# A change to a kernel

A Trainium2 kernel in raw Bass. Each change is traced through the code before it is run; then its result is given, and at the end why.

## The inputs

From the reference program:

~~~python
D_MODEL = 1024
BATCH = 1
SEQ = 256
DEPTH = 1
MEM_LEN = 256
HEAD_DIM = 64
N_HEADS = D_MODEL // HEAD_DIM
N_KV_GROUPS = 4
HEADS_PER_GROUP = N_HEADS // N_KV_GROUPS
CMP_BLOCK = 32
CMP_STRIDE = 16
SEL_BLOCK = 64
SEL_TOP_N = 16
WINDOW = 512
Q_BLOCK = 128
SEL_Q_CHUNK = 16
CONV_CH = D_MODEL
CONV_WIDTH = 31
X_HEADS = 4
X_HEAD_DIM = D_MODEL // X_HEADS
D_FF = int(math.ceil(8 * D_MODEL / 3 / 256)) * 256
REL_BUCKETS = 32
REL_MAX_DIST = 128
EPS = 1e-6
SPLIT_SIZES = (
    2 * CONV_CH,
    N_HEADS * HEAD_DIM,
    N_KV_GROUPS * HEAD_DIM,
    N_KV_GROUPS * HEAD_DIM,
    N_KV_GROUPS * HEAD_DIM,
    N_KV_GROUPS * HEAD_DIM,
    N_KV_GROUPS * HEAD_DIM,
    N_KV_GROUPS * HEAD_DIM,
    3 * N_HEADS,
    D_MODEL,
    D_MODEL,
)
N_IN = sum(SPLIT_SIZES)
SPLIT_POINTS = tuple(int(v) for v in np.cumsum(SPLIT_SIZES)[:-1])
D_MIX = D_MODEL
D_A = D_MIX // 2
D_B = D_MIX - D_A
A_GROUPS = 8
A_GROUP_DIM = D_A // A_GROUPS
CHUNK = 128
B_HEADS = 8
N_KEYS = 128
def setup_inputs(seed=0):
    out = dict(first_inputs(seed))
    for name, value in second_inputs(seed + 1).items():
        if name != "x":
            out[name + "_2"] = value
    return out
def setup_inputs(seed=0):
    import zlib
    import numpy as np
    out = dict(_drawn_inputs(seed))
    spreads = {}
    factors = {'norm_mix_g': 3.104,
     'conv_ln_g': 2.726,
     'norm_x_g': 6.649,
     'ln_v_g_2': 10.55,
     'ln_v_b_2': 9.861,
     'b_spatial_2': 10.412,
     'out_norm_a_g_2': 10.774,
     'out_norm_b_g_2': 10.305,
     'norm2_g_2': 9.936,
     'final_norm_g_2': 8.178,
     'conv_dw_b': 3.234,
     'conv_ln_b': 4.726,
     'norm_ffn_g': 4.305}
    for name, (base, spread) in spreads.items():
        noise = np.random.default_rng([zlib.crc32(name.encode()), seed]).standard_normal(out[name].shape)
        drawn = base * np.exp(spread * noise) if base else spread * noise
        out[name] = __import__('jax').numpy.asarray(drawn.astype(out[name].dtype))
    for name, factor in factors.items():
        out[name] = (out[name] * factor).astype(out[name].dtype)
    return out
~~~

## The kernel

This version passes the check below. Parts that the changes do not touch are left out, as marked.

~~~python
from contextlib import ExitStack
import math
import numpy as np
import concourse.bass as bass
from concourse import mybir
F32 = mybir.dt.float32
F32R = mybir.dt.float32r
U32 = mybir.dt.uint32
ALU = mybir.AluOpType
ACT = mybir.ActivationFunctionType
AX = mybir.AxisListType.X
P = 128
S = 256
TT = S // P
SHIFTS = 16
D = 1024
KC = D // P
RING = 4
EPS = 1e-6
NEG = -1e30
MAX_FLOOR = -1e29
G, R, HD = 4, 4, 64
NH = G * R
CONV_W = 31
CMP_BLOCK, CMP_STRIDE = 32, 16
NCMP = (S - CMP_BLOCK) // CMP_STRIDE + 1
XH, XHD = 4, 256
FC = 22
H2, HD2 = 8, 64
PH, TOPK, NK = 8, 16, 128
NEXP = 128
EARLY = NEXP // 2
TB = 4
# ... lines 34 to 40 stand in the diff
GATE_UNITS = 16 - len(HEADS_ALONE)
PWOUT = [(0, 0), (0, 1), (0, 2), (1, 0), (0, 3), (1, 1), (0, 4), (1, 2), (0, 5), (1, 3), (0, 6), (1, 4), (0, 7), (1, 5), (1, 6), (1, 7)]
for _name, _n in STAGES:
    FIRST[_name] = UNITS
    UNITS += _n
(G_MIX, G_X, G_FFN, G_FINAL, G_NORM1, G_NORM2, CONV_B, CONV_LNG, CONV_LNB, G_OUT2, G_BOTH) = range(11)
def build(nc, stream, xT_d, memT_d, cols_d, dw_d, onehot_d, relb_d, pos_d, w1_d, w2_d, ident_d, iota_d,
          lnv_d, rope_d, wsT_d, bs_d, lc_d, skT_d, fg_d, out_d):
    ctx = ExitStack()
    with ctx:
        def sb(name, shape, dt=F32):
            return ctx.enter_context(nc.sbuf_tensor(name, shape, dt))
        def sem(name):
            return ctx.enter_context(nc.semaphore(name))
# ... lines 55 to 57 left out
        a_hi = sb("operand_hi", [P, KC, S], F32R)
        a_lo = sb("operand_lo", [P, KC, S], F32R)
# ... lines 60 to 62 left out
        ident = sb("ident", [P, P])
        ones = sb("ones_mean", [P, P])
        std = sb("std", [P, S])
# ... lines 66 to 68 left out
        eps = sb("eps", [P, 1])
        mx = sb("row_max", [P, 2, 6])
        sums = sb("row_sum", [P, 2, 6])
        rinv = sb("row_scale", [P, 2, 6])
        def at(offset, *dims):
            n = int(np.prod(dims))
            v = arena[:, offset:offset + n]
            if len(dims) == 2:
                v = v.rearrange("p (a b) -> p a b", a=dims[0])
            elif len(dims) == 3:
                v = v.rearrange("p (a b c) -> p a b c", a=dims[0], b=dims[1])
            elif len(dims) == 4:
                v = v.rearrange("p (a b c d) -> p a b c d", a=dims[0], b=dims[1], c=dims[2])
            return v
        xT = at(0, KC, S)
# ... lines 84 to 91 left out
        bias = at(17408, NH, 384)
# ... lines 93 to 106 left out
        cols = at(32568, 11, KC)
# ... lines 108 to 116 left out
        ua, va = at(6144, TT, 512), at(7168, TT, 512)
        q2, k2, v2 = (at(8192 + 1024 * n, TT, 512) for n in range(3))
        wsT = at(11264, 8, P)
        lnv = at(12288, 2, 512)
        rope = at(13312, TT, 2, 32)
        bs = at(13440, 8)
        stat = at(13448, 32)
        qk2T = at(13824, 2, 4, S)
        lc = at(15872, TT, S)
        mix = at(16384, 2, TT, 512)
# ... lines 127 to 133 stand in the diff
        sc = at(20480, TT, 2 * PH, NK)
        cand = at(20480, TT * PH, TOPK, TOPK)
        rest = at(24576, 256)
# ... lines 137 to 155 left out
        bank = [ctx.enter_context(nc.psum_tensor(f"bank{b}", [P, 512], F32)) for b in range(8)]
        bias_d = nc.dram_tensor("bias_rows", [NH, SHIFTS, 512], F32, kind="Internal")
# ... lines 158 to 160 left out
        unit_done = sem("unit_done")
        bank_free = [sem(f"bank_free{b}") for b in range(8)]
        act_seq, dve_seq, pool_seq = sem("act_seq"), sem("dve_seq"), sem("pool_seq")
        consts_in, const2_in, lnv_in = sem("consts_in"), sem("const2_in"), sem("lnv_in")
# ... lines 165 to 169 left out
        col_sum = sem("col_sum")
# ... lines 171 to 175 left out
        opnd_hi = sem("opnd_hi")
# ... lines 177 to 214 left out
        stat_ready = sem("stat_ready")
        stat_std = sem("stat_std")
        ln2 = sem("ln2")
        mixed = sem("mixed")
        roped = sem("roped")
        qk_t = sem("qk_t")
        s2 = sem("s2")
        s2_biased = sem("s2_biased")
        s2_exp = sem("s2_exp")
        p2t = sem("p2t")
# ... lines 225 to 230 stand in the diff
        c_exp = sem("c_exp")
        c_sub = sem("c_sub")
        tile_act = sem("tile_act")
# ... lines 234 to 242 left out
        U = FIRST
        (O_MEM, O_MIX, O_CONV, O_Y, O_X, O_XO, O_FFN, O_2, O_MIX2, O_PEER, O_EXP) = range(11)
# ... lines 245 to 247 left out
        (N_MIX, N_X, N_FFN, N_2, N_PEER) = range(5)
        SQUARED = [1 + KC * (k - 1) for k in range(6)]
        uses, filled, base = [0] * 8, {}, {}
# ... lines 251 to 254 left out
        def emptied(eng, name):
            b, n = filled[name]
            eng.wait_ge(bank_free[b], n)
        block = ctx.enter_context(nc.Block())
        @block.sync
        def _(sp):
# ... lines 261 to 278 left out
        def _(pe):
            def take(b, name=None):
                if uses[b]:
                    pe.wait_ge(bank_free[b], uses[b])
                uses[b] += 1
                if name is not None:
                    filled[name] = (b, uses[b])
            def drained(*banks):
                for b in banks:
                    pe.wait_ge(bank_free[b], uses[b])
# ... lines 289 to 296 left out
            def project_cols(u, b, name=None, first=None):
                s = u % RING
                unit(u)
                take(b, name)
                for c in range(KC):
                    c0 = slice(c * P, (c + 1) * P)
                    if first is not None:
                        chunk_ready(first, c)
                    m = three(bank[b][:, 0:S], w_hi[:, s, c0], w_lo[:, s, c0], a_hi[:, c, :], a_lo[:, c, :],
                              c == 0, c == KC - 1)
                m.then_inc(unit_done, 1)
            def project_rows(u0, b, name, first=None):
                for t in range(TT):
                    take(b + t, (name, t))
                for j in range(4):
                    row_unit(u0, j, b, first)
# ... lines 313 to 327 left out
            def operand(k):
                if k in FROM_PSUM:
                    drained(4, 5, 6, 7)
                else:
                    pe.wait_ge(opnd_ready, READY[k])
            def norm(k, b=3):
                take(b, ("norm", k))
                for c in range(KC):
                    pe.wait_ge(norm_sq, SQUARED[k] + c + 1 if k else 1)
                    m = pe.matmul(bank[b][:, 0:S], ones[:], sq[:, c, :], start=c == 0, stop=c == KC - 1)
                m.then_inc(norm_sum, 1)
            def norm_cols(k, b):
                take(b, ("cols", k))
                for c in range(KC):
                    pe.wait_ge(norm_sq, SQUARED[k] + c + 1)
                    for t in range(TT):
                        m = pe.matmul(bank[b][:, 2 * t:2 * t + 2], sq[:, c, t * P:(t + 1) * P], mean2[:, c, :],
                                      start=c == 0 and t == 0, stop=c == KC - 1, skip_group_check=True)
                m.then_inc(col_sum, 1)
# ... lines 347 to 455 left out
            def rows_out(u, n, xh, xl, name, landed_bank):
                unit(u)
                if n == 0:
                    for b in range(4):
                        take(b, (name, b))
                for c in range(KC):
                    c0 = slice(c * P, (c + 1) * P)
                    m = three(bank[c // 2][:, (c % 2) * S:(c % 2 + 1) * S], w_hi[:, u % RING, c0], w_lo[:, u % RING, c0],
                              xh, xl, n == 0 and c % 2 == 0, n == KC - 1, skip_group_check=True)
                    if n == KC - 1 and c in (1, 3, 5):
                        m.then_inc(landed_bank, 1)
                m.then_inc(unit_done, 1)
# ... lines 468 to 536 left out
            def ffn_up(u, slot, b, free, first=None):
# ... lines 538 to 546 left out
                m.then_inc(unit_done, 1)
            def ffn_down(u, slot, f, par, first=False, last=False):
                pe.wait_ge(lo_ready, u + 1)
                pe.wait_ge(hid_ready, f + 1)
                for c in range(KC):
# ... lines 552 to 557 stand in the diff
                    b = 4 + 2 * ((k + 1) % 2)
                    for n in range(2):
                        had = uses[b + n] + (1 if (k + 1) % 2 == 0 else 0) + k // 2
                        ffn_up(i * 12 + (u0 + 2 + 3 * k + n), (u0 + 2 + 3 * k + n) % RING, b + n, i * 2 + had)
                    ffn_down(i * 12 + (u0 + 4 + 3 * k), (u0 + 4 + 3 * k) % RING, i * 4 + k, k % 2, first and k == 0)
# ... lines 563 to 572 left out
            f = FC - 1
            u = u0 + 2 + 3 * (f - 1)
            for n in range(2):
                ffn_up(u + n, (u + n) % RING, 6 + n, uses[6 + n] + f // 2)
            for b in (4, 5, 6, 7):
# ... lines 578 to 588 stand in the diff
                    take(6 + half, ("qk", n, half))
                    for j in range(2):
                        c = 2 * half + j
                        for t in range(TT):
                            src = (q2, k2)[n][:, t, c * P:(c + 1) * P]
# ... lines 594 to 660 stand in the diff
                take(b, ("sk", hp))
                for t in range(TT):
                    m = pe.matmul(bank[b][:, t * NK:(t + 1) * NK], qq[:, hp, t * P:(t + 1) * P], skT[:, hp % 2, :],
                                  start=True, stop=True)
# ... lines 665 to 673 stand in the diff
                        for half in range(2):
                            b = 2 * t + half
                            take(b)
                            for j in range(4):
                                pe.matmul(bank[b][:, j * P:(j + 1) * P], xT[:, 4 * half + j, t * P:(t + 1) * P], ident[:],
                                          start=j == 0, stop=False, skip_group_check=True)
            subkey_scores(2 * PH - 1)
            def expert_up(u, slot, b, free, first=None):
# ... lines 682 to 689 left out
                m.then_inc(unit_done, 1)
# ... lines 691 to 826 left out
        def _(act):
# ... lines 828 to 833 left out
            def hi_to(n):
                for u in range(rounded[0], min(n, UNITS)):
                    hi(u, u % RING)
                rounded[0] = max(rounded[0], n)
            def after(ins):
                ins.then_inc(act_seq, 1)
                seq[0] += 1
                act.wait_ge(act_seq, seq[0])
# ... lines 842 to 853 left out
            def norm(k, b=3):
                act.wait_ge(norm_sum, k + 1)
                act.activation(std[:], bank[b][:, 0:S], ACT.Sqrt, bias=eps[:, 0:1]).then_inc(bank_free[b], 1)
            def squares(c):
                act.activation(sq[:, c, :], xT[:, c, :], ACT.Square).then_inc(norm_sq, 1)
            def residual_squares(name):
                for j in range(KC):
                    hi_to(U[name] + j + RING)
                    emptied(act, (name, j))
                    squares(j)
            def scaled_operand(k, gain):
                operand(k, lambda c: xT[:, c, :], lambda c: None, scale=lambda c: cols[:, gain, c:c + 1])
            def operand(k, source, ready, first=0, scale=None):
                hi_to(FIRST_USE[k] + RING - 1)
                act.wait_ge(unit_done, FIRST_USE[k]) if FIRST_USE[k] else None
                for c in range(KC):
                    ready(c)
                    act.activation(a_hi[:, c, :], source(c), ACT.Copy, scale=1.0 if scale is None else scale(c))\
                       .then_inc(opnd_hi, 1)
            def normed_operand(k, n):
                operand(k, lambda c: hf[:, c, :], lambda c: act.wait_ge(norm_out, KC * n + c + 1))
            def row_std(v, n):
                act.wait_ge(stat_ready, n)
                act.activation(v, v, ACT.Sqrt, bias=eps[:, 0:1]).then_inc(stat_std, 1)
# ... lines 878 to 987 left out
            def tail_operand(name, k, gain, released):
                act.wait_ge(unit_done, FIRST_USE[k] - 1)
                for c in range(KC):
                    emptied(act, (name, c // 2))
                    if c == released:
                        act.wait_ge(unit_done, FIRST_USE[k])
                    act.activation(a_hi[:, c, :], xT[:, c, :], ACT.Copy, scale=cols[:, gain, c:c + 1]).then_inc(opnd_hi, 1)
                for c in range(KC):
                    squares(c)
            tail_operand("wout", O_X, G_X, None)
            def x_exp(h):
# ... lines 999 to 1002 left out
                for t in range(TT):
                    ins = act.activation(xprob[:, s, t * S:(t + 1) * S], bank[6][:, t * S:(t + 1) * S], ACT.Exp,
                                         bias=mx[:, s, t:t + 1], accum_out=sums[:, s, t:t + 1])
# ... lines 1006 to 1011 left out
            def x_hi(h):
                for k in range(2):
# ... lines 1014 to 1016 left out
                    act.activation(dst[:, c, :], bank[(4 if h else 2) + k][:, 0:S], ACT.Copy).then_inc(opnd_hi, 1)
# ... lines 1018 to 1046 left out
            def ffn_hi(par, f):
                act.wait_ge(ffn_prod, f + 1)
                act.activation(h_hi[:, par, :], act2[:, par, :], ACT.Copy).then_inc(hid_hi, 1)
# ... lines 1050 to 1064 left out
            f = FC - 1
            u = u0 + 2 + 3 * (f - 1)
            rounded[0] = u + 3
            hi_to(u + RING)
            ffn_silu(1, n0[2] + 1 + f // 2)
# ... lines 1070 to 1080 stand in the diff
            act.activation(pcol, pcol, ACT.Sqrt).then_inc(col_std, 1)
            act.wait_ge(col_std, 4)
            def copy_scaled(name, dst, col, func=ACT.Copy):
                from_unit(U[name] + 3)
# ... lines 1085 to 1092 stand in the diff
            def rotated_copies(n):
                for half in range(2):
                    act.wait_ge(qk_t, 2 * n + half + 1)
# ... lines 1096 to 1104 stand in the diff
                for t in range(TT):
# ... lines 1106 to 1135 stand in the diff
                act.activation(sc[:, :, hp, :], bank[b][:, 0:S].rearrange("p (t k) -> p t k", t=TT), ACT.Copy)\
# ... lines 1137 to 1142 stand in the diff
            normed_operand(O_EXP, 1)
            u0 = U["expert_u"]
            def early_gelu(i, k):
                u = u0 + k
                hi(i * RING + (u + 3), (u + 3) % RING)
                act.wait_ge(unit_done, i * RING + (u + 1))
                tile = wall[:, bass.ds(i * RING + k, 1), :].rearrange("p a t -> p (a t)")
                act.activation(tile, bank[4 + k % 2][:, 0:S], ACT.Gelu_apprx_tanh).then_inc(bank_free[4 + k % 2], 1)
# ... lines 1151 to 1154 left out
            for t in range(TT):
                act.activation(pick[:, 2, t, :], pick[:, 2, t, :], ACT.Exp, scale=rcol[:, t:t + 1]).then_inc(c_exp, 1)
# ... lines 1157 to 1168 left out
            for n in range(BLOCKS):
# ... lines 1170 to 1176 left out
                act.wait_ge(unit_done, u0 + n + 1)
                if gated < S:
                    act.activation(wall[:, EARLY + n, gated:S], bank[4 + q][:, gated:S], ACT.Gelu_apprx_tanh)
                act.activation(bank[4 + q][:, 0:gated], bank[4 + q][:, 0:gated], ACT.Gelu_apprx_tanh).then_inc(tile_act, 1)
            u0 = U["expert_v"]
            def down(i, k):
                n = i * RING + k
                act.wait_ge(unit_done, n + u0)
# ... lines 1185 to 1197 left out
            for n in range(NEXP - RING, NEXP - 1):
                act.wait_ge(unit_done, u0 + n)
                hidden_hi(n + 1, (n + 1) % 2)
# ... lines 1201 to 1207 stand in the diff
            def lo(u, slot):
                dve.wait_ge(hi_ready, u + 1)
                dve.tensor_tensor(w_lo[:, slot, :], raw[:, slot, :], w_hi[:, slot, :].bitcast(F32), ALU.subtract)\
                   .then_inc(lo_ready, 1)
            def lo_to(n):
                for u in range(split_done[0], min(n, UNITS)):
                    lo(u, u % RING)
                split_done[0] = max(split_done[0], n)
            def after(ins):
                ins.then_inc(dve_seq, 1)
                seq[0] += 1
                dve.wait_ge(dve_seq, seq[0])
            def from_unit(u):
                lo_to(u + RING)
                dve.wait_ge(unit_done, u + 1)
            def rstd(b_name):
                emptied(dve, b_name)
                after(dve.reciprocal(std[:], std[:]))
# ... lines 1226 to 1230 left out
            def scaled_rest(k, gain):
                lo_to(FIRST_USE[k] + RING - 1)
                for c in range(KC):
                    dve.wait_ge(opnd_hi, KC * k + c + 1)
                    dve.scalar_tensor_tensor(a_lo[:, c, :], xT[:, c, :], cols[:, gain, c:c + 1], a_hi[:, c, :].bitcast(F32),
                                             ALU.mult, ALU.subtract).then_inc(opnd_ready, 1)
            def operand_rest(k, source):
                lo_to(FIRST_USE[k] + RING - 1)
                h0 = KC * k
                for c in range(KC):
                    dve.wait_ge(opnd_hi, h0 + c + 1)
                    dve.tensor_tensor(a_lo[:, c, :], source(c), a_hi[:, c, :].bitcast(F32), ALU.subtract)\
                       .then_inc(opnd_ready, 1)
            def residual(name):
                for j in range(KC):
                    from_unit(U[name] + j)
                    b, _ = filled[(name, j)]
                    dve.tensor_tensor(xT[:, j, :], bank[b][:, 0:S], xT[:, j, :], ALU.add).then_inc(bank_free[b], 1)
                for j in range(KC):
                    emptied(dve, (name, j))
# ... lines 1251 to 1262 left out
            def glu(j):
                dve.wait_ge(unit_done, U["uconv"] + 2 * j + 2)
                emptied(dve, ("uconv", 2 * j + 1))
                b, _ = filled[("uconv", 2 * j)]
# ... lines 1267 to 1269 left out
            def tap(n):
# ... lines 1271 to 1273 left out
                if k == 0:
                    ins = dve.tensor_scalar(cacc[:, c, :], v, w, cols[:, CONV_B, c:c + 1], ALU.mult, ALU.add)
# ... lines 1276 to 1404 left out
            def tail_rest(name, landed_bank, k, gain):
                lo_to(FIRST_USE[k] + RING - 1)
                add_bank(name, 0, landed_bank, FIRST_USE[k])
                add_bank(name, 1, landed_bank, FIRST_USE[k])
                rest_bank(name, 0, k, gain)
                add_bank(name, 2, landed_bank, FIRST_USE[k])
                rest_bank(name, 1, k, gain)
                add_bank(name, 3, landed_bank, FIRST_USE[k])
                rest_bank(name, 2, k, gain)
                rest_bank(name, 3, k, gain)
# ... lines 1415 to 1470 left out
            def ffn_pre(u, par):
                dve.wait_ge(unit_done, u + 1)
                dve.tensor_tensor(act2[:, par, :], bank[4 + 2 * par][:, 0:S], std[:], ALU.mult)\
                   .then_inc(bank_free[4 + 2 * par], 1)
            def ffn_gate(u, par, f, n):
                dve.wait_ge(unit_done, u + 2)
# ... lines 1477 to 1480 left out
                dve.tensor_tensor(act2[:, par, :], gate[:, par, :], act2[:, par, :], ALU.mult).then_inc(ffn_prod, 1)
# ... lines 1482 to 1500 left out
            f = FC - 1
            u = u0 + 2 + 3 * (f - 1)
            split_done[0] = u + 3
            lo_to(u + RING)
            ffn_pre(u, 1)
# ... lines 1506 to 1519 stand in the diff
            b, _ = filled[("cols", N_2)]
            dve.tensor_tensor(pcol, bank[6][:, 1:2 * TT:2], pcol, ALU.add).then_inc(bank_free[b], 1)
            emptied(dve, ("cols", N_2))
            dve.tensor_copy(stat[:, 28:30], pcol).then_inc(col_std, 1)
            dve.wait_ge(col_std, 2)
# ... lines 1525 to 1532 stand in the diff
                after(dve.bn_stats(stat[:, 8 + 6 * t:14 + 6 * t], va[:, t, :]))
                dve.bn_aggr(stat[:, 2 * t:2 * t + 2], stat[:, 8 + 6 * t:14 + 6 * t]).then_inc(stat_ready, 1)
            lo_to(U["q2"] + 1 + RING)
            var = stat[:, 0:4].rearrange("p (t a) -> p t a", a=2)[:, :, 1]
            dve.wait_ge(stat_std, 1)
            after(dve.reciprocal(var, var))
            for t in range(TT):
# ... lines 1540 to 1542 left out
                dve.tensor_tensor(va[:, t, :], va[:, t, :], lnv[:, 1, :], ALU.add).then_inc(ln2, 1)
                lo_to(U["q2"] + 2 + t + RING)
            dve.wait_ge(const2_in, 96)
            def rotate(name, rows, t):
# ... lines 1547 to 1551 left out
                for k, dst in enumerate((tmpA, tmpB)):
                    ins = dve.tensor_tensor(dst[:, t, :].rearrange("p (a b) -> p a b", b=32), x3,
                                            rope[:, t, k, :].unsqueeze(1).to_broadcast([P, 16, 32]), ALU.mult)
                after(ins)
                after(dve.tensor_tensor(xh[:, :, 0, :], ca[:, :, 0, :], sa[:, :, 1, :], ALU.subtract))
                ins = dve.tensor_tensor(xh[:, :, 1, :], ca[:, :, 1, :], sa[:, :, 0, :], ALU.add)
                if t == 0:
# ... lines 1559 to 1640 stand in the diff
            dve.reciprocal(rcol, rcol).then_inc(col_std, 1)
            def top16(x, values, places, spare):
                after(dve.max(values[:, 0:8], x))
# ... lines 1644 to 1669 left out
            dve.tensor_tensor(pick[:, 2, :, :].rearrange("p t (h k) -> p (t h) k", k=TOPK), cval,
                              cval[:, :, 0:1].to_broadcast([P, TT * PH, TOPK]), ALU.subtract).then_inc(c_sub, 1)
# ... lines 1672 to 1696 left out
            def build_hots(n):
# ... lines 1698 to 1700 left out
                for j in range(TB):
                    token = slice(n * TB + j, n * TB + j + 1)
                    ins = dve.tensor_scalar(row_hot[q][j], iota_k[:], routeT[:, 0, token], routeT[:, 2, token], ALU.is_equal, ALU.mult)
                ins.then_inc(hot_ready, 1)
# ... lines 1705 to 1711 left out
            def gate_tile(n):
# ... lines 1713 to 1716 left out
                dve.tensor_tensor(v, bank[4 + q][:, 0:TB * (n + 1)], v, ALU.mult).then_inc(bank_free[4 + q], 1)
            def hidden_lo(n, par):
                dve.wait_ge(ehid_hi, n + 1)
                dve.tensor_tensor(h_lo[:, par, :], wall[:, bass.ds(n, 1), :].rearrange("p a t -> p (a t)"),
                                  h_hi[:, par, :].bitcast(F32), ALU.subtract).then_inc(ehid_ready, 1)
# ... lines 1722 to 1746 left out
            dve.wait_ge(unit_done, UNITS)
            for t in range(TT):
                for half in range(2):
                    after(dve.tensor_copy(fin[:, t, half * 512:(half + 1) * 512], bank[2 * t + half][:, :]))
            dve.tensor_tensor_reduce(fsq[:, 0, :], fin[:, 0, :], fin[:, 0, :], 1.0 / D, 0.0, ALU.mult, ALU.add, sums[:, 0, 0:1])\
# ... lines 1752 to 1758 stand in the diff
                dve.scalar_tensor_tensor(fin[:, t, :], fin[:, t, :], sums[:, 0, t:t + 1], fg, ALU.mult, ALU.mult).then_inc(fin_out, 1)
def c_units(w):
    k, n = w.shape
    return w.reshape(KC, P, n // P, P).transpose(2, 1, 0, 3).reshape(n // P, P, D)
def r_units(w):
    return w.reshape(4, 2, P, 512).transpose(0, 2, 1, 3).reshape(4, P, D)
# ... lines 1765 to 1771 left out
def kernel(**inputs):
# ... lines 1773 to 1786 left out
    ffn = [fa[0], fb[0]]
# ... lines 1788 to 1791 left out
    w2i = a["w_in_2"][0]
    eu = a["expert_u_2"][0].reshape(NEXP, P, KC, P).transpose(0, 3, 2, 1).reshape(NEXP, P, D)
    ev = a["expert_v_2"][0].reshape(NEXP, P, D)
    stream = np.concatenate([
        c_units(xkv[:, :D]), r_units(xkv[:, D:D + 512]), r_units(xkv[:, D + 512:]), c_units(wkc), c_units(wvc),
# ... lines 1797 to 1804 stand in the diff
        np.concatenate([a["out_norm_a_g_2"][0], a["out_norm_b_g_2"][0]]))], axis=1)
    onehot = np.zeros((32, 512), np.float32)
    m = np.arange(S)
# ... lines 1808 to 1810 left out
    lc = np.where(seen > 0, np.log(np.maximum(seen, 1)), NEG).astype(np.float32).reshape(TT, P, S).transpose(1, 0, 2)
# ... lines 1812 to 1814 left out
    host = {
# ... lines 1816 to 1818 left out
        "ident": np.eye(P, dtype=np.float32), "iota": np.tile(np.arange(P, dtype=np.float32), (P, 1)),
# ... lines 1820 to 1832 left out
~~~

## The check

Each version is built for the chip and then run in the instruction-level simulator with its race detector on. The run must end, and the outputs must be finite and agree with the reference within bounds. A version can fail by a data race, a semaphore race, a deadlock, NaN or inf, wrong values, a read of memory that it has not written, or a refusal by the build. The simulator fills memory that was never written with NaN and refuses most reads of bytes that still belong to an earlier tile.

## Change 1, to the kernel above

~~~diff
--- before.py
+++ after.py
@@ -34,7 +34,7 @@
 BLOCKS = S // TB
 STAGES = [("xk", 8), ("xv", 8), ("kc", 2), ("vc", 2), ("uconv", 16), ("q", 8), ("ks", 2), ("kw", 2), ("gates", 1), ("v", 4),
           ("gattn", 8), ("gconv", 8), ("pwout", 16), ("xq", 8), ("xo", 8),
-          ("ffn", 3 * FC), ("va", 4), ("q2", 4), ("k2", 4), ("v2", 4), ("ua", 4), ("wout2", 8),
+          ("ffn", 3 * FC), ("va", 4), ("q2", 4), ("k2", 4), ("ua", 4), ("v2", 4), ("wout2", 8),
           ("wq2", 2 * PH), ("expert_u", NEXP), ("expert_v", NEXP)]
 FIRST, UNITS = {}, 0
 HEADS_ALONE = (5, 10, 15)
@@ -127,7 +127,8 @@
         tmpA = at(18432, TT, 512)
         tmpB = at(19456, TT, 512)
         prob2 = at(20480, 2, 512)
-        pT2 = at(21504, 2, 512)
+        pT2 = at(21504, 8, 512)
+        rinv8 = at(13480, 8, 2)
         qq = at(16384, 2 * PH, S)
         eq = at(16384, P, TOPK)
         prod = at(18432, PH, TOPK, TOPK)
@@ -225,6 +226,9 @@
         o2 = sem("o2")
         mix_ready = sem("mix_ready")
         mix_t = sem("mix_t")
+        mix_split = sem("mix_split")
+        wout2_bank = sem("wout2_bank")
+        ffn_bank = sem("ffn_bank")
         sk_s = sem("sk_s")
         routed = sem("routed")
         route_t = sem("route_t")
@@ -552,6 +556,8 @@
                     c0 = slice(c * P, (c + 1) * P)
                     m = three(bank[c // 2][:, (c % 2) * S:(c % 2 + 1) * S], w_hi[:, slot, c0], w_lo[:, slot, c0],
                               h_hi[:, par, :], h_lo[:, par, :], first and c % 2 == 0, last, skip_group_check=True)
+                    if last and c in (1, 3, 5):
+                        m.then_inc(ffn_bank, 1)
                 m.then_inc(unit_done, 1)
             def ffn_four(i, first=False):
                 for k in range(4):
@@ -578,11 +584,11 @@
                 uses[b] += FC // 2
             ffn_down(u + 2, (u + 2) % RING, f - 1, (f - 1) % 2)
             ffn_down(u + 3, (u + 3) % RING, f, f % 2, last=True)
+            project_rows(U["va"], 4, "va", O_2)
             norm_cols(N_2, 6)
-            project_rows(U["va"], 0, "va", O_2)
             norm(N_2, 7)
-            project_rows(U["q2"], 2, "q2")
-            project_rows(U["k2"], 0, "k2")
+            project_rows(U["q2"], 0, "q2")
+            project_rows(U["k2"], 2, "k2")
             def rotated_transposes(n):
                 pe.wait_ge(roped, n + 1)
                 for half in range(2):
@@ -594,67 +600,78 @@
                             m = pe.transpose(bank[6 + half][:, j * S + t * P:j * S + (t + 1) * P], src, ident[:])
                     m.then_inc(qk_t, 1)
             rotated_transposes(0)
-            project_rows(U["v2"], 4, "v2")
+            project_rows(U["ua"], 4, "ua")
             rotated_transposes(1)
-            drained(0, 1, 6, 7)
+            pe.wait_ge(ln2, TT)
+            pe.wait_ge(const2_in, 96)
+            for t in range(TT):
+                take(t, ("mixed", t))
+                for g in range(8):
+                    m = pe.matmul(bank[t][:, g * 64:(g + 1) * 64], wsT[:, g, :], va[:, t, g * 64:(g + 1) * 64], start=True, stop=True)
+                m.then_inc(mixed, 1)
+            drained(6, 7)
             def scores2(h):
-                r, c, b = slice((h % 2) * HD2, (h % 2 + 1) * HD2), h // 2, h % 2
-                take(b, ("s2", h))
+                r, c = slice((h % 2) * HD2, (h % 2 + 1) * HD2), h // 2
+                take(4, ("s2", h))
                 for t in range(TT):
-                    m = pe.matmul(bank[b][:, t * S:(t + 1) * S], qk2T[r, 0, c, t * P:(t + 1) * P], qk2T[r, 1, c, :],
+                    m = pe.matmul(bank[4][:, t * S:(t + 1) * S], qk2T[r, 0, c, t * P:(t + 1) * P], qk2T[r, 1, c, :],
                                   start=True, stop=True)
                 m.then_inc(s2, 1)
+            def transposes2(h):
+                pe.wait_ge(s2_exp, h + 1)
+                take(5, ("p2t", h))
+                for kt in range(2):
+                    for t in range(TT):
+                        m = pe.transpose(bank[5][:, kt * S + t * P:kt * S + (t + 1) * P],
+                                         prob2[:, h % 2, t * S + kt * P:t * S + (kt + 1) * P], ident[:])
+                m.then_inc(p2t, 1)
             def values2(h):
-                s = h % 2
+                b = 6 + h % 2
                 emptied(pe, ("p2t", h))
-                take(4 + s, ("o2", h))
+                if h == 0:
+                    for t in range(TT):
+                        emptied(pe, ("v2", t))
+                take(b, ("o2", h))
                 for t in range(TT):
                     for kt in range(2):
-                        m = pe.matmul(bank[4 + s][:, t * HD2:(t + 1) * HD2], pT2[:, s, kt * S + t * P:kt * S + (t + 1) * P],
+                        m = pe.matmul(bank[b][:, t * HD2:(t + 1) * HD2], pT2[:, h, kt * S + t * P:kt * S + (t + 1) * P],
                                       v2[:, kt, h * HD2:(h + 1) * HD2], start=kt == 0, stop=kt == 1)
                 m.then_inc(o2, 1)
+            def mix_transposes(half):
+                pe.wait_ge(mix_ready, TT * (half + 1))
+                for c in range(4 * half, 4 * half + 4):
+                    take(c, ("mixT", c))
+                    for t in range(TT):
+                        m = pe.transpose(bank[c][:, t * P:(t + 1) * P], mix[:, c // 4, t, (c % 4) * P:(c % 4 + 1) * P], ident[:])
+                    m.then_inc(mix_t, 1)
+            def mix_out(n):
+                pe.wait_ge(mix_split, max(n + 1, 4))
+                rows_out(U["wout2"] + n, n, a_hi[:, n, :], a_lo[:, n, :], "wout2", wout2_bank)
             scores2(0)
-            for h in range(H2):
-                s = h % 2
+            for t in range(TT):
+                take(2 + t, ("v2", t))
+            for h in range(4):
+                row_unit(U["v2"], h, 2)
+                scores2(h + 1)
+                transposes2(h)
+            values2(0)
+            values2(1)
+            scores2(5)
+            values2(2)
+            transposes2(4)
+            values2(3)
+            mix_transposes(0)
+            for h in range(5, H2):
+                mix_out(h - 5)
                 if h + 1 < H2:
                     scores2(h + 1)
-                if h == 0:
-                    for t in range(TT):
-                        take(6 + t, ("ua", t))
-                if h < 4:
-                    row_unit(U["ua"], h, 6)
-                if h == 6:
-                    pe.wait_ge(ln2, TT)
-                    pe.wait_ge(const2_in, 96)
-                    for t in range(TT):
-                        take(6 + t, ("mixed", t))
-                        for g in range(8):
-                            m = pe.matmul(bank[6 + t][:, g * 64:(g + 1) * 64], wsT[:, g, :], va[:, t, g * 64:(g + 1) * 64],
-                                          start=True, stop=True)
-                        m.then_inc(mixed, 1)
-                pe.wait_ge(s2_exp, h + 1)
-                take(2 + s, ("p2t", h))
-                for kt in range(2):
-                    for t in range(TT):
-                        m = pe.transpose(bank[2 + s][:, kt * S + t * P:kt * S + (t + 1) * P],
-                                         prob2[:, s, t * S + kt * P:t * S + (kt + 1) * P], ident[:])
-                m.then_inc(p2t, 1)
-                if h:
-                    values2(h - 1)
+                transposes2(h)
+                values2(h - 1)
             values2(H2 - 1)
-            pe.wait_ge(mix_ready, 2 * TT)
-            for c in range(KC):
-                b = 4 + cj % 4
-                cj += 1
-                take(b, ("mixT", c))
-                for t in range(TT):
-                    m = pe.transpose(bank[b][:, t * P:(t + 1) * P], mix[:, c // 4, t, (c % 4) * P:(c % 4 + 1) * P], ident[:])
-                m.then_inc(mix_t, 1)
-            operand(O_MIX2)
-            for n in range(8):
-                project_cols(U["wout2"] + n, 4 + cj % 4, ("wout2", n))
-                cj += 1
-            norm_cols(N_PEER, 6)
+            mix_out(3)
+            mix_transposes(1)
+            for n in range(4, 8):
+                mix_out(n)
             def subkey_scores(hp):
                 b = 6 + hp % 2
                 emptied(pe, ("wq2", hp))
@@ -665,9 +682,10 @@
                 m.then_inc(sk_s, 1)
             for n in range(2 * PH):
                 project_cols(U["wq2"] + n, 4 + n % 2, ("wq2", n), O_PEER if n == 0 else None)
-                if n == 0:
+                if n == 1:
+                    norm_cols(N_PEER, 6)
                     norm(N_PEER, 7)
-                else:
+                if n:
                     subkey_scores(n - 1)
                 if n == 2:
                     for t in range(TT):
@@ -1070,11 +1088,8 @@
             hi_to(u + 1 + RING)
             ffn_hi(1, f)
             hi_to(U["va"] + RING - 1)
-            for b in range(4):
-                emptied(act, ("ffn", b))
-                for c in (2 * b, 2 * b + 1):
-                    squares(c)
-            scaled_operand(O_2, G_BOTH)
+            tail_operand("ffn", O_2, G_BOTH, None)
+            hi_to(U["va"] + 3 + RING)
             pcol, pcolq = stat[:, 24:26], stat[:, 26:28]
             act.wait_ge(col_sum, 1)
             act.wait_ge(col_std, 1)
@@ -1085,8 +1100,9 @@
                 for t in range(TT):
                     b, _ = filled[(name, t)]
                     act.activation(dst[:, t, :], bank[b][:, :], func, scale=col[:, t:t + 1]).then_inc(bank_free[b], 1)
+            norm(N_2, 7)
             copy_scaled("va", va, pcol, ACT.Gelu_apprx_tanh)
-            norm(N_2, 7)
+            hi_to(U["q2"] + 1 + RING)
             row_std(stat[:, 0:4].rearrange("p (t a) -> p t a", a=2)[:, :, 1], TT)
             copy_scaled("q2", q2, pcolq)
             copy_scaled("k2", k2, pcol)
@@ -1096,9 +1112,8 @@
                     act.activation(qk2T[:, n, 2 * half:2 * half + 2, :].rearrange("p a b -> p (a b)"), bank[6 + half][:, :],
                                    ACT.Copy).then_inc(bank_free[6 + half], 1)
             rotated_copies(0)
-            copy_scaled("v2", v2, pcol)
+            copy_scaled("ua", ua, pcol, ACT.Gelu_apprx_tanh)
             rotated_copies(1)
-            hi_to(U["ua"] + RING)
             def exp2(h):
                 s = h % 2
                 act.wait_ge(s2_biased, h + 1)
@@ -1106,30 +1121,34 @@
                     v = prob2[:, s, t * S:(t + 1) * S]
                     ins = act.activation(v, v, ACT.Exp, bias=mx[:, s, t:t + 1], accum_out=sums[:, s, t:t + 1])
                 ins.then_inc(s2_exp, 1)
+            def probs_copy(h):
+                act.wait_ge(p2t, h + 1)
+                act.activation(pT2[:, h, :], bank[5][:, :], ACT.Copy).then_inc(bank_free[5], 1)
+            def mix_hi(half):
+                for c in range(4 * half, 4 * half + 4):
+                    act.wait_ge(mix_t, c + 1)
+                    act.activation(a_hi[:, c, :], bank[c][:, 0:S], ACT.Copy, scale=cols[:, G_OUT2, c:c + 1]).then_inc(opnd_hi, 1)
             exp2(0)
-            for h in range(H2):
-                s = h % 2
+            for h in range(4):
+                hi_to(U["v2"] + h + 1 + RING)
+                probs_copy(h)
+                exp2(h + 1)
+            copy_scaled("v2", v2, pcol)
+            exp2(5)
+            probs_copy(4)
+            row_std(stat[:, 4:6], TT + 1)
+            mix_hi(0)
+            for h in range(5, H2):
+                hi_to(U["wout2"] + h - 5 + 1 + RING)
                 if h + 1 < H2:
                     exp2(h + 1)
-                act.wait_ge(p2t, h + 1)
-                if h >= 2:
-                    act.wait_ge(o2, h - 1)
-                act.activation(pT2[:, s, :], bank[2 + s][:, :], ACT.Copy).then_inc(bank_free[2 + s], 1)
-                if h < 4:
-                    hi_to(U["ua"] + h + 1 + RING)
-                if h == 4:
-                    copy_scaled("ua", ua, pcol, ACT.Gelu_apprx_tanh)
-            row_std(stat[:, 4:8], TT + 1)
-            for c in range(KC):
-                act.wait_ge(mix_t, c + 1)
-                b, _ = filled[("mixT", c)]
-                act.activation(a_hi[:, c, :], bank[b][:, 0:S], ACT.Copy, scale=cols[:, G_OUT2, c:c + 1]).then_inc(opnd_hi, 1)
-            residual_squares("wout2")
-            scaled_operand(O_PEER, G_NORM2)
+                probs_copy(h)
+            row_std(stat[:, 6:8], TT + 2)
+            hi_to(U["wout2"] + 3 + 1 + RING)
+            mix_hi(1)
+            hi_to(U["wq2"] + RING - 1)
+            tail_operand("wout2", O_PEER, G_NORM2, KC - 1)
             rcol = sums[:, 1, 0:TT]
-            act.wait_ge(col_sum, 2)
-            act.activation(rcol, bank[6][:, 0:2 * TT:2], ACT.Sqrt, bias=eps[:, 0:1]).then_inc(bank_free[6], 1)
-            norm(N_PEER, 7)
             def subkey_copy(hp):
                 act.wait_ge(sk_s, hp + 1)
                 b, _ = filled[("sk", hp)]
@@ -1137,6 +1156,10 @@
                    .then_inc(bank_free[b], 1)
             for j in range(2 * PH):
                 copy_cols("wq2", j, qq[:, j, :])
+                if j == 1:
+                    act.wait_ge(col_sum, 2)
+                    act.activation(rcol, bank[6][:, 0:2 * TT:2], ACT.Sqrt, bias=eps[:, 0:1]).then_inc(bank_free[6], 1)
+                    norm(N_PEER, 7)
                 if j:
                     subkey_copy(j - 1)
             subkey_copy(2 * PH - 1)
@@ -1201,7 +1224,7 @@
                 hi_end = u0 + n + 3
                 if hi_end < UNITS:
                     hi(hi_end, hi_end % RING)
-            row_std(sums[:, 0, 0:TT], TT + 2)
+            row_std(sums[:, 0, 0:TT], TT + 3)
         @block.vector
         def _(dve):
             split_done, seq = [0], [0]
@@ -1506,14 +1529,8 @@
             ffn_gate(u, 1, f, n0[3] + 1 + f // 2)
             lo_to(u + 1 + RING)
             hidden_rest(1, hid_hi, hid_ready, FC)
-            lo_to(U["va"] + RING - 1)
-            dve.wait_ge(unit_done, U["va"])
-            for b in range(4):
-                v = xT[:, 2 * b:2 * b + 2, :].rearrange("p a b -> p (a b)")
-                dve.tensor_tensor(v, v, bank[b][:, :], ALU.add).then_inc(bank_free[b], 1)
-            for b in range(4):
-                emptied(dve, ("ffn", b))
-            scaled_rest(O_2, G_BOTH)
+            tail_rest("ffn", ffn_bank, O_2, G_BOTH)
+            lo_to(U["va"] + 3 + RING)
             pcol, pcolq = stat[:, 24:26], stat[:, 26:28]
             dve.wait_ge(col_sum, 1)
             after(dve.tensor_scalar(pcol, bank[6][:, 0:2 * TT:2], EPS, EPS * EPS, ALU.mult, ALU.add))
@@ -1525,8 +1542,9 @@
             dve.reciprocal(pcol, pcol).then_inc(col_std, 1)
             dve.wait_ge(col_std, 3)
             dve.tensor_scalar(pcolq, pcol, HD2 ** -0.5, None, ALU.mult).then_inc(col_std, 1)
-            for j in range(4):
-                lo_to(U["va"] + j + RING)
+            rstd(("norm", N_2))
+            for c in range(KC):
+                dve.scalar_tensor_tensor(xT[:, c, :], xT[:, c, :], cols[:, G_FINAL, c:c + 1], std[:], ALU.mult, ALU.mult)
             dve.wait_ge(lnv_in, 32)
             for t in range(TT):
                 emptied(dve, ("va", t))
@@ -1559,82 +1577,91 @@
                     after(ins)
                 else:
                     ins.then_inc(roped, 1)
-            for name, rows, beside in (("q2", q2, "k2"), ("k2", k2, "v2")):
+            for name, rows, beside in (("q2", q2, "k2"), ("k2", k2, "ua")):
                 lo_to(U[beside] + RING)
                 rotate(name, rows, 0)
                 lo_to(U[beside] + 1 + RING)
                 rotate(name, rows, 1)
                 lo_to(U[beside] + 2 + RING)
                 lo_to(U[beside] + 3 + RING)
-            lo_to(U["ua"] + RING)
             def bias2(h):
                 s = h % 2
                 dve.wait_ge(s2, h + 1)
                 if h >= 2:
                     dve.wait_ge(p2t, h - 1)
                 for t in range(TT):
-                    ins = dve.tensor_tensor_reduce(prob2[:, s, t * S:(t + 1) * S], bank[s][:, t * S:(t + 1) * S], lc[:, t, :],
+                    ins = dve.tensor_tensor_reduce(prob2[:, s, t * S:(t + 1) * S], bank[4][:, t * S:(t + 1) * S], lc[:, t, :],
                                                    1.0, -3e38, ALU.add, ALU.max, mx[:, s, t:t + 1])
-                ins.then_inc(bank_free[s], 1)
+                ins.then_inc(bank_free[4], 1)
                 emptied(dve, ("s2", h))
                 dve.tensor_scalar(mx[:, s, 0:TT], mx[:, s, 0:TT], -1.0, None, ALU.mult).then_inc(s2_biased, 1)
             def inverse_sums(h):
                 dve.wait_ge(s2_exp, h + 1)
-                after(dve.reciprocal(rinv[:, h % 2, 0:TT], sums[:, h % 2, 0:TT]))
+                after(dve.reciprocal(rinv8[:, h, :], sums[:, h % 2, 0:TT]))
             def values_scaled(h):
-                s = h % 2
+                b = 6 + h % 2
                 dve.wait_ge(o2, h + 1)
                 for t in range(TT):
-                    ins = dve.tensor_scalar(mix[:, 1, t, h * HD2:(h + 1) * HD2], bank[4 + s][:, t * HD2:(t + 1) * HD2],
-                                            rinv[:, s, t:t + 1], None, ALU.mult)
-                ins.then_inc(bank_free[4 + s], 1)
+                    ins = dve.tensor_scalar(mix[:, 1, t, h * HD2:(h + 1) * HD2], bank[b][:, t * HD2:(t + 1) * HD2],
+                                            rinv8[:, h, t:t + 1], None, ALU.mult)
+                ins.then_inc(bank_free[b], 1)
                 emptied(dve, ("o2", h))
-            def residual_scaled(first, last):
-                for c in range(first, last):
-                    dve.scalar_tensor_tensor(xT[:, c, :], xT[:, c, :], cols[:, G_FINAL, c:c + 1], std[:], ALU.mult, ALU.mult)
-            bias2(0)
-            for h in range(H2):
-                if h:
-                    inverse_sums(h - 1)
-                if h + 1 < H2:
-                    bias2(h + 1)
-                if h:
-                    values_scaled(h - 1)
-                if h < 4:
-                    lo_to(U["ua"] + h + 1 + RING)
-                if h == 0:
-                    rstd(("norm", N_2))
-                elif h < 5:
-                    residual_scaled(2 * (h - 1), 2 * h)
-            for t in range(TT):
+            def spatial_gate(t):
                 emptied(dve, ("ua", t))
                 dve.wait_ge(mixed, t + 1)
                 for g in range(8):
                     g0 = slice(g * 64, (g + 1) * 64)
-                    ins = dve.scalar_tensor_tensor(mix[:, 0, t, g0], bank[6 + t][:, g0], bs[:, g:g + 1], ua[:, t, g0],
+                    ins = dve.scalar_tensor_tensor(mix[:, 0, t, g0], bank[t][:, g0], bs[:, g:g + 1], ua[:, t, g0],
                                                    ALU.add, ALU.mult)
-                ins.then_inc(bank_free[6 + t], 1)
+                ins.then_inc(bank_free[t], 1)
                 emptied(dve, ("mixed", t))
-            inverse_sums(H2 - 1)
+            def mix_squares(half):
+                for t in range(TT):
+                    n = 4 + 2 * half + t
+                    after(dve.tensor_tensor_reduce(tmpA[:, t, :], mix[:, half, t, :], mix[:, half, t, :], 1.0 / 512, 0.0, ALU.mult,
+                                                   ALU.add, stat[:, n:n + 1]))
+                dve.tensor_copy(stat[:, 20 + half:21 + half], stat[:, 5 + 2 * half:6 + 2 * half]).then_inc(stat_ready, 1)
+            def mix_scaled(half):
+                dve.wait_ge(stat_std, 2 + half)
+                after(dve.reciprocal(stat[:, 4 + 2 * half:6 + 2 * half], stat[:, 4 + 2 * half:6 + 2 * half]))
+                for t in range(TT):
+                    dve.tensor_scalar(mix[:, half, t, :], mix[:, half, t, :], stat[:, 4 + 2 * half + t:5 + 2 * half + t], None, ALU.mult)\
+                       .then_inc(mix_ready, 1)
+            def mix_lo(half):
+                for c in range(4 * half, 4 * half + 4):
+                    dve.wait_ge(opnd_hi, KC * O_MIX2 + c + 1)
+                    dve.scalar_tensor_tensor(a_lo[:, c, :], bank[c][:, 0:S], cols[:, G_OUT2, c:c + 1], a_hi[:, c, :].bitcast(F32),
+                                             ALU.mult, ALU.subtract).then_inc(mix_split, 1)
+            bias2(0)
+            for h in range(4):
+                lo_to(U["v2"] + h + RING)
+                bias2(h + 1)
+                inverse_sums(h)
+                if h in (0, 1):
+                    spatial_gate(h)
+                if h == 2:
+                    mix_squares(0)
+            lo_to(U["wout2"] + RING)
+            values_scaled(0)
+            bias2(5)
+            inverse_sums(4)
+            mix_scaled(0)
+            for h in (1, 2, 3):
+                values_scaled(h)
+            mix_lo(0)
+            for h in range(5, H2):
+                lo_to(U["wout2"] + h - 5 + 1 + RING)
+                if h + 1 < H2:
+                    bias2(h + 1)
+                inverse_sums(h)
+                values_scaled(h - 1)
             values_scaled(H2 - 1)
-            for k in range(2):
-                for t in range(TT):
-                    after(dve.tensor_tensor_reduce(tmpA[:, 0, :], mix[:, k, t, :], mix[:, k, t, :], 1.0 / 512, 0.0, ALU.mult,
-                                                   ALU.add, stat[:, 4 + 2 * k + t:5 + 2 * k + t]))
-            dve.tensor_copy(stat[:, 20:21], stat[:, 7:8]).then_inc(stat_ready, 1)
-            dve.wait_ge(stat_std, 2)
-            after(dve.reciprocal(stat[:, 4:8], stat[:, 4:8]))
-            for k in range(2):
-                for t in range(TT):
-                    dve.tensor_scalar(mix[:, k, t, :], mix[:, k, t, :], stat[:, 4 + 2 * k + t:5 + 2 * k + t], None, ALU.mult)\
-                       .then_inc(mix_ready, 1)
-            for c in range(KC):
-                dve.wait_ge(opnd_hi, KC * O_MIX2 + c + 1)
-                b, _ = filled[("mixT", c)]
-                dve.scalar_tensor_tensor(a_lo[:, c, :], bank[b][:, 0:S], cols[:, G_OUT2, c:c + 1], a_hi[:, c, :].bitcast(F32),
-                                         ALU.mult, ALU.subtract).then_inc(bank_free[b], 1)
-            residual("wout2")
-            scaled_rest(O_PEER, G_NORM2)
+            mix_squares(1)
+            lo_to(U["wout2"] + 3 + RING)
+            mix_scaled(1)
+            lo_to(U["wout2"] + 3 + 1 + RING)
+            mix_lo(1)
+            tail_rest("wout2", wout2_bank, O_PEER, G_NORM2)
             after(dve.tensor_copy(iota_k[:], iota))
             rcol = sums[:, 1, 0:TT]
             emptied(dve, ("cols", N_PEER))
@@ -1752,7 +1779,7 @@
                .then_inc(fin_copy, 1)
             dve.tensor_tensor_reduce(fsq[:, 1, :], fin[:, 1, :], fin[:, 1, :], 1.0 / D, 0.0, ALU.mult, ALU.add, sums[:, 0, 1:2])\
                .then_inc(stat_ready, 1)
-            dve.wait_ge(stat_std, 3)
+            dve.wait_ge(stat_std, 4)
             after(dve.reciprocal(sums[:, 0, 0:TT], sums[:, 0, 0:TT]))
             dve.wait_ge(fg_in, 16)
             for t in range(TT):
@@ -1797,8 +1824,8 @@
         c_units(glu), c_units(wq[:, feats]), c_units(wks), c_units(wkw), c_units(gates),
         r_units(np.concatenate([wvs, wvw], axis=1)), c_units(wga[:, feats]), c_units(wgc[:, feats]),
         np.stack([(pw, wout)[kind][n] for kind, n in PWOUT]), c_units(a["xq_w"][0]), a["xo_w"][0].reshape(KC, P, D),
-        np.stack(ffn)] + [r_units(w2i[:, 512 * n:512 * (n + 1)]) for n in (1, 2, 3, 4, 0)] + [
-        c_units(a["w_out_2"][0]), c_units(a["w_query_2"][0]), eu, ev])
+        np.stack(ffn)] + [r_units(w2i[:, 512 * n:512 * (n + 1)]) for n in (1, 2, 3, 0, 4)] + [
+        a["w_out_2"][0].reshape(KC, P, D), c_units(a["w_query_2"][0]), eu, ev])
     cols = np.stack([chunks(v)[:, :, 0] for v in (
         a["norm_mix_g"][0], a["norm_x_g"][0], a["norm_ffn_g"][0], a["final_norm_g"], a["norm1_g_2"][0], a["norm2_g_2"][0],
         a["conv_dw_b"][0], a["conv_ln_g"][0], a["conv_ln_b"][0],
~~~

### Trace

1. Hunks in order.
 - Stage table and host stream: `ua` moves before `v2`; `w_out_2` is reshaped to row form.
 - `pT2` becomes eight slots at 21504; new `rinv8` at 13480; new semaphores `mix_split`, `wout2_bank`, `ffn_bank`.
 - `ffn_down` raises `ffn_bank` on c 1, 3, 5.
 - PE: va goes to banks 4/5, q2 to 0/1, k2 to 2/3, ua to 4/5, `mixed` to 0/1, scores to 4, transposed probabilities to 5, v2 to 2/3, values to 6/7, `mixT` c to bank c, wout2 through `rows_out` in banks 0-3. `norm_cols(N_PEER, 6)` moves inside the wq2 loop.
 - ACT: `tail_operand` for ffn and wout2, `probs_copy`, `mix_hi`, `row_std` in two halves, last count TT + 3.
 - DVE: `tail_rest`, early residual scaling, `spatial_gate`, `mix_squares`, `mix_scaled`, `mix_lo`; final `stat_std` 4.

2. Stream order. The stages are now va, q2, k2, ua, v2. The old host tuple (1, 2, 3, 4, 0) matched va, q2, k2, v2, ua, so ua is slice 0 and v2 slice 4. The new (1, 2, 3, 0, 4) matches. `a["w_out_2"][0].reshape(KC, P, D)` gives unit n the rows n*128 onward, which `rows_out` contracts against `a_hi[:, n, :]`. Consistent.

3. Space. `stat` covers 13448-13480, `rinv8` covers 13480-13496, and `qk2T` starts at 13824, so these are disjoint. `pT2` now covers 21504-25600, beside `prob2` at 20480-21504. `sc`, `cand` and `rest` overlap it but serve the later routing. Apart from `bias`, the other occupants of that range stand in left-out lines, as do those of 6144-7168, where ua is now written earlier. Nothing printed shows a conflict.

4. Can the ffn tail overwrite `a_hi` too early? The last two ffn units are u+2 and u+3, both downs, which read `h_hi`; the ups are u and u+1. `act.wait_ge(unit_done, FIRST_USE[k] - 1)`, with FIRST_USE taken as `U["va"]` = u+4 (its definition is left out), covers both ups. `last` is true once, so `ffn_bank` gets exactly three increments, for banks 0, 1 and 2. The body of `add_bank` is left out; it already serves the tail of `wout`.

5. Early residual scaling writes xT in place after `rstd(("norm", N_2))`. That waits for ACT's Sqrt, which waits `norm_sum`, which follows all eight squares that read xT. ACT's operand copies were met through `opnd_hi` by DVE. The wait chain orders the write.

6. Attention, h = 0. PE runs `scores2(0)` in bank 4 after ua is drained, v2 row unit 0, then `scores2(1)`, whose take waits for `bias2(0)`. `transposes2(0)` waits `s2_exp` 1 and takes bank 5; `probs_copy(0)` frees it. DVE does `bias2(1)`, `inverse_sums(0)`, `spatial_gate(0)`. Could `prob2` slot 0 be overwritten by `bias2(2)`? It waits `p2t` 1, so the transposes of head 0 are done. Could `sums` slot 0 be overwritten by `exp2(2)`? It waits `s2_biased` 3, and `bias2(2)` is issued after `inverse_sums(0)` has passed its `after`. Both orders hold.

7. After the four heads: `values2(0)` and `values2(1)` fill banks 6 and 7 once v2 is emptied. `scores2(5)` waits for bias2(4). `values2(2)` needs bank 6, freed by `values_scaled(0)`, which DVE runs right after `lo_to(U["wout2"] + RING)`; ACT's h = 3 trip supplied hi up to v2+8 = wout2+4. `transposes2(4)` needs `s2_exp` 5, supplied by the loop. `values2(3)` needs `values_scaled(1)`, which sits after `mix_scaled(0)`. That waits `stat_std` 2; ACT's `row_std` needs `stat_ready` 3 (two from bn, one from `mix_squares(0)`) and, before it, `probs_copy(4)`. PE reaches `transposes2(4)` before `values2(3)`, so this part advances.

8. `mix_transposes(0)` waits `mix_ready` 2 and takes banks 0-3. Banks 0 and 1 were last used by `mixed` and freed by `.then_inc(bank_free[t], 1)` in `spatial_gate`; banks 2 and 3 by v2 and freed in `copy_scaled`. The takes pass, and each `take(c, ("mixT", c))` adds one to `uses[c]`. Call the new value N for bank 0: N-1 uses have been freed, and the mixT use is pending.

9. Who frees that use? The readers of the mixT banks are `mix_hi` and `mix_lo`. `mix_hi(0)` ends in `.then_inc(opnd_hi, 1)`. `mix_lo(0)` ends in `.then_inc(mix_split, 1)`. The removed DVE line ended in `.then_inc(bank_free[b], 1)`, and nothing replaces it. A search of the printed increments on banks 0-3 in this stretch finds only the q2, k2, v2 copies, `spatial_gate` and the ffn/wout2 tails, each paired with its own take.

10. Does the next taker wait on it? `mix_out(0)` waits `mix_split` 4, which the four `mix_lo(0)` instructions reach, so the data are safe to overwrite. It then calls `rows_out(..., n=0)`, which runs `take(b, (name, b))` for b = 0..3. `take` executes `if uses[b]: pe.wait_ge(bank_free[b], uses[b])`, so the wait is for `bank_free[0]` >= N. The semaphore stands at N-1. `mix_split` does not feed this wait, and `take` has no bypass.

11. Could a surplus increment cover it? Banks 0-3 have one free per named use in printed code: ffn by the tail, q2/k2/v2 by ACT, `mixed` by DVE. The only later increment on bank 0 would be the wout2 tail's, and that needs `wout2_bank` from the very unit that is blocked. Earlier left-out uses belong to code that passed with the same counting `take`; a lasting surplus there is not shown.

12. Consequence. PE stops before wout2 unit 0. DVE goes on to `lo_to` and to `bias2(6)`, which waits `s2` 7, and `scores2(6)` sits behind the blocked take. ACT stops in `exp2(6)` on `s2_biased` 7. Nothing else can raise `bank_free[0]`.

13. The rest. Banks 4-7 have the same gap: `mix_transposes(1)` takes them, `mix_lo(1)` does not free them, and `project_cols` of wq2 would wait on bank 4. The wout2 tail's `released` of KC-1 fits unit 7, which reads only `a_hi[:, 7, :]`. `stat_ready` ends at TT+3 and `stat_std` at 4, matching the two halves plus the last.

14. Weighing. The missing release is met on every schedule, at the first `take` of `rows_out` for wout2. The early ua write and the larger `pT2` rest on left-out lines and show no fault. The forecast is a hang, with PE waiting on `bank_free[0]` for ever.

Verdict before the run: it deadlocks (chance of passing: 5 in 100).

### Result

The version deadlocked.

~~~text
DeadlockException: Deadlock detected!
simulate(): machine quiescent with 13 timeline(s) still parked — deadlock:
  Core 0: DVE waits for ACT, ACT waits for PE, PE waits for DVE.
  The program has branches, so an instruction said to be still to come may never run.
  Core 0: DVE is stuck at I-10383 (TensorTensor, kernel.py:1233): hi_ready (Sem104) is 191 and must be >= 192. ACT I-7798 (Activation, kernel.py:851) would add 1, but ACT is stuck at it; 107 more instructions would add to it.
  Core 0: ACT is stuck at I-7798 (Activation, kernel.py:851): unit_done (Sem106) is 187 and must be >= 188. PE I-4644 (Matmult, kernel.py:298) would add 1, but comes 25 instructions after I-4619, where PE is stuck; 47 more instructions would add to it.
  Core 0: PE is stuck at I-4619 (EventSemaphore, just before kernel.py:296): bank_free0 (Sem107) is 24 and must be >= 25. DVE I-10452 (TensorTensor, kernel.py:1421) would add 1, but comes 48 instructions after I-10383, where DVE is stuck.
  Core 0: SP is
~~~

## Trying a fix

Steps 8 to 13 found it: PE waits at `bank_free0` 24 for 25, the unreleased mixT use. DVE (`hi_ready` 191 of 192) and ACT (`unit_done` 187 of 188) are parked behind wout2 unit 0. `mix_lo` must release all eight banks; `mix_out` can wait on that release.

~~~diff
--- before.py
+++ after.py
@@ -227,5 +227,4 @@
         mix_ready = sem("mix_ready")
         mix_t = sem("mix_t")
-        mix_split = sem("mix_split")
         wout2_bank = sem("wout2_bank")
         ffn_bank = sem("ffn_bank")
@@ -646,5 +645,5 @@
                     m.then_inc(mix_t, 1)
             def mix_out(n):
-                pe.wait_ge(mix_split, max(n + 1, 4))
+                emptied(pe, ("mixT", n))
                 rows_out(U["wout2"] + n, n, a_hi[:, n, :], a_lo[:, n, :], "wout2", wout2_bank)
             scores2(0)
@@ -1632,5 +1631,5 @@
                     dve.wait_ge(opnd_hi, KC * O_MIX2 + c + 1)
                     dve.scalar_tensor_tensor(a_lo[:, c, :], bank[c][:, 0:S], cols[:, G_OUT2, c:c + 1], a_hi[:, c, :].bitcast(F32),
-                                             ALU.mult, ALU.subtract).then_inc(mix_split, 1)
+                                             ALU.mult, ALU.subtract).then_inc(bank_free[c], 1)
             bias2(0)
             for h in range(4):
~~~

Each mixT take now has one release, after both readers of the bank. Unit 0 takes banks 0 to 3, so all four low halves are met; units 4 to 7 wait for their own bank, and wq2 then finds banks 4 to 7 free. The counts close on the printed code. The risk is a later fault that the hang hid, in the wout2 tail or the moved peer norm, where helper bodies are left out. Chance of passing: 85 in 100.

The patched version passed the check.

The run confirms that the hang is gone; the patched version was not run on a chip. The patch cures the fault by adding the owed releases, and gives up only the semaphore `mix_split`. The release on banks 4 to 7 was not tested alone. In the cause, "must release all eight banks" is too strong: a wait in `mix_transposes` that counted no use would owe no release.

## Why change 1 failed

The rule stands in `take`: every call adds one to `uses[b]`, and the next call waits until `bank_free[b]` has counted as many releases. Before the change each mixT use got its release from the DVE loop that ended in `.then_inc(bank_free[b], 1)`.

A chip would hang too (not run): the code waits on a semaphore value that nothing reaches, and the Trainium skill's page on debugging hangs lists unsatisfiable semaphore waits as a cause.

The trace in hindsight. The forecast was right. Steps 8 to 10 decided it: N is 25 and N-1 is 24.

Step 12 is false in "ACT stops in `exp2(6)` on `s2_biased` 7" and in DVE going on to `bias2(6)`. ACT stops earlier, in `hi_to(U["wout2"] + h - 5 + 1 + RING)`, and DVE in its `lo_to`.

Step 11 is false in "from the very unit that is blocked": unit n = 0 is blocked, while `wout2_bank` rises under `n == KC - 1`, in unit 7.

Step 13's second gap, on banks 4 to 7, is real by the code, though the failing run stopped before it. The patched version closes it through `mix_lo(1)`.

Steps 3, 4, 5 and 11 leaned on left-out lines. The first result settles step 11's doubt about a surplus release.

To carry over. When a change moves a bank's hand-over from a counted release to another semaphore, check each counting `take` against its release: the other semaphore may order the data and still leave the next `take` one short.
